# A change to a kernel

A Trainium2 kernel in raw Bass. Each change is traced through the code before it is run; then its result is given, and at the end why.

## The inputs

From the reference program:

~~~python
D_MODEL = 1024
BATCH = 1
SEQ = 512
DEPTH = 1
HEAD_DIM = 64
NSA_HEADS = 8
NSA_KV_HEADS = 2
NSA_REP = NSA_HEADS // NSA_KV_HEADS
CMP_LEN = 32
CMP_STRIDE = 16
CMP_HID = 256
SEL_LEN = 64
SEL_TOPN = 16
WINDOW = 512
SEL_FORCE = 1e4
MLA_HEADS = 8
Q_LORA = 256
KV_LORA = 128
QK_NOPE = 64
QK_ROPE = 32
V_DIM = 64
ROPE_THETA = 10000.0
N_BUCKETS = 32
MAX_DISTANCE = 2048
PEER_HEADS = 8
PEER_NKEYS = 128
PEER_EXPERTS = PEER_NKEYS * PEER_NKEYS
PEER_QDIM = 256
PEER_TOPK = 16
PEER_CHUNK = 128
Q_BLOCK = 128
EPS = 1e-6
NEG = -1e30
NSA_WIDTH = NSA_HEADS * HEAD_DIM
MLA_WIDTH = MLA_HEADS * V_DIM
KV_WIDTH = NSA_KV_HEADS * HEAD_DIM
IN_SIZES = (NSA_WIDTH,) + (KV_WIDTH,) * 6 + (3 * NSA_HEADS, Q_LORA, KV_LORA, QK_ROPE)
IN_TOTAL = NSA_WIDTH + 6 * KV_WIDTH + 3 * NSA_HEADS + Q_LORA + KV_LORA + QK_ROPE
kernel_name = "hymba_nsa_mla_peer_block"
_drawn_inputs = setup_inputs
def setup_inputs(seed: int = 0) -> dict:
    key = jax.random.key(seed)
    k = jax.random.split(key, 26)
    L = DEPTH
    def nrm(kk, shape, scale):
        return jax.random.normal(kk, shape, jnp.float32) * scale
    def gain(kk, shape):
        return 1.0 + 0.05 * jax.random.normal(kk, shape, jnp.float32)
    positions = (jnp.arange(SEQ, dtype=jnp.int32)[None, :]
                 + jax.random.randint(k[1], (BATCH, 1), 0, 4096, dtype=jnp.int32))
    return {
        "x": nrm(k[0], (BATCH, SEQ, D_MODEL), 1.0),
        "positions": positions,
        "norm1_g": gain(k[2], (L, D_MODEL)),
        "w_in": nrm(k[3], (L, D_MODEL, IN_TOTAL), D_MODEL ** -0.5),
        "cmp_pos": nrm(k[4], (L, CMP_LEN, HEAD_DIM), 0.1),
        "cmp_k_w1": nrm(k[5], (L, CMP_LEN * HEAD_DIM, CMP_HID), (CMP_LEN * HEAD_DIM) ** -0.5),
        "cmp_k_w2": nrm(k[6], (L, CMP_HID, HEAD_DIM), CMP_HID ** -0.5),
        "cmp_v_w1": nrm(k[7], (L, CMP_LEN * HEAD_DIM, CMP_HID), (CMP_LEN * HEAD_DIM) ** -0.5),
        "cmp_v_w2": nrm(k[8], (L, CMP_HID, HEAD_DIM), CMP_HID ** -0.5),
        "t5_bias": nrm(k[9], (N_BUCKETS, NSA_HEADS), 0.5),
        "q_norm_g": gain(k[10], (L, Q_LORA)),
        "w_q_up": nrm(k[11], (L, Q_LORA, MLA_HEADS * (QK_NOPE + QK_ROPE)), Q_LORA ** -0.5),
        "kv_norm_g": gain(k[12], (L, KV_LORA)),
        "w_kv_up": nrm(k[13], (L, KV_LORA, MLA_HEADS * (QK_NOPE + V_DIM)), KV_LORA ** -0.5),
        "grp_norm_nsa": gain(k[14], (L, NSA_WIDTH)),
        "grp_norm_mla": gain(k[15], (L, MLA_WIDTH)),
        "w_out": nrm(k[16], (L, NSA_WIDTH + MLA_WIDTH, D_MODEL), (NSA_WIDTH + MLA_WIDTH) ** -0.5),
        "norm2_g": gain(k[17], (L, D_MODEL)),
        "peer_wq": nrm(k[18], (L, D_MODEL, PEER_HEADS * PEER_QDIM), D_MODEL ** -0.5),
        "peer_keys1": nrm(k[19], (L, PEER_NKEYS, PEER_QDIM // 2), (PEER_QDIM // 2) ** -0.5),
        "peer_keys2": nrm(k[20], (L, PEER_NKEYS, PEER_QDIM // 2), (PEER_QDIM // 2) ** -0.5),
        "peer_u": nrm(k[21], (L, PEER_EXPERTS, D_MODEL), D_MODEL ** -0.5),
        "peer_v": nrm(k[22], (L, PEER_EXPERTS, D_MODEL), PEER_HEADS ** -0.5),
        "final_g": gain(k[23], (D_MODEL,)),
    }
def setup_inputs(seed=0):
    import zlib
    import numpy as np
    out = dict(_drawn_inputs(seed))
    spreads = {}
    factors = {}
    for name, (base, spread) in spreads.items():
        noise = np.random.default_rng([zlib.crc32(name.encode()), seed]).standard_normal(out[name].shape)
        drawn = base * np.exp(spread * noise) if base else spread * noise
        out[name] = jnp.asarray(drawn.astype(out[name].dtype))
    for name, factor in factors.items():
        out[name] = (out[name] * factor).astype(out[name].dtype)
    return out
~~~

## The kernel

This version passes the check below. Parts that the changes do not touch are left out, as marked.

~~~python
from contextlib import ExitStack
import numpy as np
import concourse.bass as bass
from concourse import mybir
F32 = mybir.dt.float32
F32R = mybir.dt.float32r
BF16 = mybir.dt.bfloat16
I32 = mybir.dt.int32
U32 = mybir.dt.uint32
ALU = mybir.AluOpType
ACT = mybir.ActivationFunctionType
X = mybir.AxisListType.X
P = 128
D = 1024
S = 512
QT = S // P
KD = D // P
DH = 64
# ... lines 19 to 33 left out
R_CQ, R_CKV, R_VS, R_VW, R_KR, R_G = 0, 256, 384, 512, 640, 672
# ... lines 35 to 39 left out
NKEYS = 128
TOPK = 16
PH = 8
GT = QT - 1
DT = GT * P
SLOTS = PH * TOPK
# ... lines 46 to 52 left out
class Region:
    def __init__(self, nc, start, end):
        self.nc, self.at, self.end = nc, start, end
    def take(self, name, shape, dt=F32):
        size = int(np.prod(shape[1:])) * (2 if dt == BF16 else 4)
        tensor = self.nc.alloc_sbuf_tensor_at(name, shape, dt, offset=self.at)
        self.at += (size + 31) // 32 * 32
        assert self.at <= self.end, (name, self.at, self.end)
        return tensor
# ... lines 62 to 69 left out
def project(nc, io, m, psum):
    with ExitStack() as ctx:
        sb = m.scratch().take
        m.spent = []
        def sem(name):
            m.spent.append(ctx.enter_context(nc.semaphore(name)))
            return m.spent[-1]
# ... lines 77 to 190 left out
        def _(act):
# ... lines 192 to 196 left out
            def split(i):
                w = ROW_W if i < C0 else D
                act.wait_ge(w_in[i % 2], 16 * (i // 2 + 1))
                if i >= 2:
                    act.wait_ge(tile_mm, i - 1)
                act.activation(w_hi[:, i % 2, 0:w], w_raw[:, i % 2, 0:w], ACT.Copy).then_inc(whi_ok, 1)
# ... lines 203 to 277 left out
        def _(dve):
# ... lines 279 to 283 left out
            def split(i):
                w = ROW_W if i < C0 else D
                dve.wait_ge(whi_ok, i + 1)
                dve.tensor_tensor(w_lo[:, i % 2, 0:w], w_raw[:, i % 2, 0:w], w_hi[:, i % 2, 0:w].bitcast(F32),
                                  ALU.subtract).then_inc(wlo_ok, 1)
            dve.memset(t5x[BUCKETS:BUCKETS + 1, :], NEG).then_inc(neg_ok, 1)
            for t in range(QT):
# ... lines 291 to 295 left out
                dve.tensor_scalar(stat[:, 1, t:t + 1], stat[:, 0, t:t + 1], 1.0 / D, EPS, ALU.mult, ALU.add).then_inc(x_var, 1)
# ... lines 297 to 300 left out
                dve.tensor_scalar(scale[:, t, :], m.eye[:, :], stat[:, 3, t:t + 1], None, ALU.mult).then_inc(x_dg, 1)
# ... lines 302 to 304 left out
            for k in range(KD):
                dve.wait_ge(hhi_ok, k + 1)
                dve.scalar_tensor_tensor(out=h_lo[:, k, :], in0=psum[:, k, :], scalar=g1[:, k:k + 1],
                                         in1=h_hi[:, k, :].bitcast(F32), op0=ALU.mult, op1=ALU.subtract).then_inc(h_ok, 1)
# ... lines 309 to 314 left out
            def angles():
# ... lines 316 to 320 left out
                dve.tensor_scalar(turns[:, 0, :], a, 1 / (2 * np.pi), None, ALU.mult).then_inc(step, 1)
# ... lines 322 to 332 left out
            def norms():
# ... lines 334 to 336 left out
                for t in range(QT):
                    dve.tensor_scalar(lat[:, t, 0:256], m.rows[:, t, R_CQ:R_CKV], m.lstat[:, 2, t:t + 1], None, ALU.mult)
                    dve.tensor_scalar(lat[:, t, 256:384], m.rows[:, t, R_CKV:R_VS], m.lstat[:, 2, QT + t:QT + t + 1],
                                      None, ALU.mult).then_inc(lat_ok, 1)
            def rotate_keys():
# ... lines 342 to 344 left out
                for n, (xx, tt) in enumerate(((k1, cos), (k2, sin), (k1, sin), (k2, cos))):
                    dve.tensor_tensor(kpart[:, n], xx, tt, ALU.mult).then_inc(step, 1)
# ... lines 347 to 350 left out
            def rotate_queries(t):
# ... lines 352 to 355 left out
                for n, (xx, tt) in enumerate(((q1, cos_t), (q2, sin_t), (q1, sin_t), (q2, cos_t))):
                    dve.tensor_tensor(part[:, n, t], xx, tt, ALU.mult).then_inc(step, 1)
# ... lines 358 to 362 left out
            def blocks():
                dve.wait_ge(pair_ok, 128)
                for c in range(2):
                    for g in range(GROUPS):
                        raw = pairs[:, c, g, :]
                        raw = bass.AP(tensor=raw.tensor, offset=raw.offset,
# ... lines 369 to 371 left out
            for j in range(N_COLS):
                if j % 2 == 1:
# ... lines 374 to 377 left out
                    else:
                        dve.tensor_scalar(m.qT[:, j - C_Q, :], psum[:, j, :], NSA_SCALE, None, ALU.mult).then_inc(cols_v, 1)
# ... lines 380 to 431 left out
        def _(pe):
# ... lines 433 to 447 left out
            for k in range(KD):
                pe.wait_ge(wlo_ok, k + 1)
                for t in range(QT):
                    ts = slice(t * P, (t + 1) * P)
                    for b, (lo, hi) in enumerate(((0, S), (S, ROW_W))):
                        for n, (h, w) in enumerate(((h_hi, w_hi), (h_hi, w_lo), (h_lo, w_hi))):
                            mm = pe.matmul(psum[:, 2 * t + b, 0:hi - lo], h[:, k, ts], w[:, k % 2, lo:hi],
                                           start=(k == 0 and n == 0), stop=(k == KD - 1 and n == 2),
                                           skip_group_check=True)
# ... lines 457 to 459 left out
            for j in range(N_COLS):
# ... lines 461 to 464 left out
                hi = w_hi[:, i % 2, :].rearrange("p (k n) -> p k n", k=KD)
                lo = w_lo[:, i % 2, :].rearrange("p (k n) -> p k n", k=KD)
                product3(pe, psum[:, j, :], hi, lo, h_hi, h_lo).then_inc(tile_mm, 1)
# ... lines 468 to 537 left out
def attend(nc, io, m, psum):
# ... lines 539 to 548 left out
    with ExitStack() as ctx:
        sb = m.scratch().take
        def sem(name):
            return ctx.enter_context(nc.semaphore(name))
# ... lines 553 to 564 left out
        t_mm, t_v, t_a, v_mm = sem("t_mm"), sem("t_v"), sem("t_a"), sem("v_mm")
# ... lines 566 to 581 left out
        def copy_out(eng, u):
            i, b, g = units[u]
            eng.wait_ge(t_mm, u + 1)
# ... lines 585 to 596 left out
            else:
                nc.scalar.activation(dst, src, ACT.Copy).then_inc(t_a, 1)
# ... lines 599 to 605 left out
        def _(pe):
# ... lines 607 to 624 left out
            def turn(u):
# ... lines 626 to 636 left out
                mm.then_inc(t_mm, 1)
            def values(u):
# ... lines 639 to 654 left out
                for n in range(i + 1):
                    for k, h in enumerate(heads):
                        if b < 3:
                            lo = (R_VS, R_VW)[b - 1] + h // half * DH
# ... lines 659 to 675 left out
        def _(act):
            for s in range(n_units + DRAIN + 1):
                if s < n_units:
                    i, b, h = units[s]
                    act.wait_ge(s_in, s + 1)
                    if s >= RING:
                        act.wait_ge(t_mm, s - RING + 1)
# ... lines 683 to 690 left out
                if s > DRAIN and s - DRAIN - 1 in finish:
# ... lines 692 to 697 left out
                    act.activation(m.o_hi[:, 4 * c:4 * c + 4, i * P:(i + 1) * P],
                                   og[:, o % 2, :].rearrange("p (k n) -> p k n", k=4), ACT.Copy).then_inc(ohi_ok, 1)
# ... lines 700 to 716 left out
        def _(dve):
# ... lines 718 to 722 left out
            def factor(u):
                i, b, h = units[u]
                dve.wait_ge(e_ok, u + 1)
                gate = m.gate[:, i, :].rearrange("p (h b) -> p b h", b=3)
# ... lines 727 to 735 left out
                if u >= RING:
                    dve.wait_ge(t_mm, u - RING + 1)
# ... lines 738 to 741 left out
            dve.tensor_scalar(gate0, gate0, m.seen[:, 0:1], None, ALU.mult).then_inc(seen_ok, 1)
            dve.wait_ge(seen_ok, 1)
            for s in range(n_units + DRAIN + 1):
                if s < n_units:
# ... lines 746 to 751 left out
                    if b == 0:
# ... lines 753 to 758 left out
                        dve.tensor_tensor(out, out, top[:, s, :].unsqueeze(2).to_broadcast([P, 4, N_CMP]),
                                          ALU.subtract).then_inc(s_in, 1)
# ... lines 761 to 782 left out
def output(nc, io, m, psum):
    with ExitStack() as ctx:
        sb = m.scratch().take
        def sem(name):
            return ctx.enter_context(nc.semaphore(name))
# ... lines 788 to 799 left out
        y_sq, y_var, y_std, y_rs, y_dg, yT_mm, hi_ok, lo_ok = (
            sem("y_sq"), sem("y_var"), sem("y_std"), sem("y_rs"), sem("y_dg"), sem("yT_mm"), sem("hi_ok"), sem("lo_ok"))
# ... lines 802 to 804 left out
        def _(sp):
# ... lines 806 to 812 left out
            for t in range(QT):
                sp.wait_ge(y_ok, 2 * QT + 2 * t + 2)
                sp.dma_start(io.x2.rearrange("(t p) d -> t p d", p=P)[t], m.x[:, t, :]).then_inc(x2_out, 16)
# ... lines 816 to 820 left out
        def _(act):
            def split(k):
                act.wait_ge(m.wo_in[k % 2], 16 * (k // 2 + 1))
                act.activation(w_hi[:, k, :], m.wo_raw[:, k % 2, :], ACT.Copy).then_inc(wh_ok, 1)
# ... lines 825 to 837 left out
            for c in range(2):
                act.wait_ge(m.wq_in[c], 16)
                act.activation(m.wq_hi[:, c].rearrange("p k n -> p (k n)"), m.wq_raw[:, c].rearrange("p k n -> p (k n)"),
                               ACT.Copy).then_inc(m.wqhi_ok, 1)
            for k in range(KD):
                act.wait_ge(yT_mm, k + 1)
                act.activation(m.h_hi[:, k, :], psum[:, k, :], ACT.Copy, scale=m.gain[:, 1, k:k + 1]).then_inc(hi_ok, 1)
        @block.vector
        def _(dve):
            def split(k):
                dve.wait_ge(wh_ok, k + 1)
                dve.tensor_tensor(w_lo[:, k, :], m.wo_raw[:, k % 2, :], w_hi[:, k, :].bitcast(F32), ALU.subtract
                                  ).then_inc(wl_ok, 1)
            split(0)
            dve.wait_ge(g_mm, 1)
            dve.tensor_scalar(stat[:, 1, :], psum[:, 7, 0:2 * QT], 1.0 / NSA_W, EPS, ALU.mult, ALU.add).then_inc(g_var, 1)
# ... lines 854 to 859 left out
            for c in range(2):
                for j, (t, b) in enumerate(banks):
# ... lines 862 to 865 left out
                    dve.scalar_tensor_tensor(out=xs, in0=psum[:, j, :], scalar=stat[:, 3, 2 * t + c:2 * t + c + 1],
                                             in1=xs, op0=ALU.mult, op1=ALU.add).then_inc(y_ok, 1)
# ... lines 868 to 877 left out
            dve.scalar_tensor_tensor(out=m.h_tok[:, :], in0=m.x[:, GT, :], scalar=stat2[:, 3, GT:GT + 1],
                                     in1=g2_row[:, :], op0=ALU.mult, op1=ALU.mult).then_inc(m.htok_ok, 1)
# ... lines 880 to 884 left out
            for k in range(KD):
                dve.wait_ge(hi_ok, k + 1)
                dve.scalar_tensor_tensor(out=m.h_lo[:, k, :], in0=psum[:, k, :], scalar=m.gain[:, 1, k:k + 1],
                                         in1=m.h_hi[:, k, :].bitcast(F32), op0=ALU.mult, op1=ALU.subtract
                                         ).then_inc(lo_ok, 1)
        @block.tensor
        def _(pe):
            def product(j, k, start, stop):
                t, b = banks[j]
                ts, bs = slice(t * P, (t + 1) * P), slice(b * S, (b + 1) * S)
                for n, (o, w) in enumerate(((m.o_hi, w_hi), (m.o_hi, w_lo), (m.o_lo, w_hi))):
                    mm = pe.matmul(psum[:, j, :], o[:, k, ts], w[:, k, bs],
                                   start=(start and n == 0), stop=(stop and n == 2), skip_group_check=True)
                return mm
# ... lines 899 to 932 left out
def peer_score(m, t, h, c):
    part, at = {GT: (m.ps_early, 0), 0: (m.ps_early, 1), 1: (m.ps_late, 0), 2: (m.ps_late, 1)}[t]
# ... lines 935 to 985 left out
def peer_scores(nc, io, m, psum):
    with ExitStack() as ctx:
        def sem(name):
            return ctx.enter_context(nc.semaphore(name))
        raw, keys = m.wq_raw, m.keys
        hi = m.wq_hi
        lo = m.wq_lo
        qp = m.qp
        keys_in, raw_in = m.keys_in, m.wq_in
        hi_ok, lo_ok = m.wqhi_ok, m.wqlo_ok
# ... lines 996 to 1005 left out
        def _(sp):
            for c in range(2):
                sp.dma_start(m.u_raw[:, c], io.uT[c]).then_inc(m.u_in[c], 16)
            with sp.Fori(1, rounds) as h:
                for c in range(2):
                    sp.wait_ge(lo_ok, 2 * h - 1 + c)
# ... lines 1012 to 1014 left out
        def _(act):
            def split(h, c):
                act.wait_ge(raw_in[c], 16 * h + 16)
                act.activation(hi[:, c].rearrange("p k n -> p (k n)"), raw[:, c].rearrange("p k n -> p (k n)"),
                               ACT.Copy).then_inc(hi_ok, 1)
            def queries(h, c):
                act.wait_ge(q_mm, 2 * h + 1 + c)
                act.activation(qp[:, c, :], psum[:, c, :], ACT.Copy).then_inc(q_ok, 1)
# ... lines 1023 to 1029 left out
        def _(dve):
            def split(h, c):
                dve.wait_ge(hi_ok, 2 * h + 1 + c)
                dve.tensor_tensor(lo[:, c].rearrange("p k n -> p (k n)"), raw[:, c].rearrange("p k n -> p (k n)"),
                                  hi[:, c].rearrange("p k n -> p (k n)").bitcast(F32), ALU.subtract).then_inc(lo_ok, 1)
# ... lines 1035 to 1051 left out
        def _(pe):
            def turn(h, first):
                for c in range(2):
                    pe.wait_ge(lo_ok, 2 * h + 1 + c)
                    if not first:
                        pe.wait_ge(q_ok, 2 * h - 1 + c)
                    product3(pe, psum[:, c, :], hi[:, c], lo[:, c], m.h_hi, m.h_lo).then_inc(q_mm, 1)
# ... lines 1059 to 1070 left out
N_TILES = NKEYS
ROUNDS = N_TILES // 2
QUAD = 4
CHUNK = P
CHUNKS = DT // CHUNK
QUADS = CHUNK // QUAD
U_BUFS = 4
U_RING = 7
V_RING = 5
ORDER = (0, 2, 1)
WHOLE = 56
PART = 32
# ... lines 1083 to 1089 stand in the diff
def quad_tile(q):
    if q < SPARSER:
        return FIRST_QUAD + q * (DENSER - FIRST_QUAD) // SPARSER
    return DENSER + (q - SPARSER) // 2
TURN_AT = tuple(quad_tile(ch * QUADS) - 1 for ch in range(CHUNKS))
DOTS_AT = ((TURN_AT[0], EARLY_DOTS), (WHOLE, 78), (ROUTED_AT[1], 82), (DENSER, SLOTS))
# ... lines 1096 to 1099 left out
def quads_of(i):
    return [q for q in range(CHUNKS * QUADS) if quad_tile(q) == i]
# ... lines 1102 to 1108 left out
def gates_of(io, first, count):
# ... lines 1110 to 1116 left out
def experts(nc, io, m, psum):
    with ExitStack() as ctx:
        sb = m.scratch().take
        def sem(name):
            return ctx.enter_context(nc.semaphore(name))
        hi = sb("u_hi", [P, 2, KD, P], F32R)
        lo = sb("u_lo", [P, 2, KD, P], F32R)
        act_out = sb("act_out", [P, 2, DT])
        raw_in = m.u_in + [sem("u_in2"), sem("u_in3")]
        hi_ok, a_mm, a_ok = sem("uhi_ok"), sem("a_mm"), sem("a_ok")
        lo_ok = sem("ulo_ok")
        a_out, w_out = m.a_out, m.w_out
        r_step, routed_ok, g_exp, g_norm, slot_mm, slots_ok = (
            sem("r_step"), sem("routed_ok"), sem("g_exp"), sem("g_norm"), sem("slot_mm"), sem("slots_ok"))
        hot_ok, is1_ok, w_mm, w_ok = sem("hot_ok"), sem("is1_ok"), sem("w_mm"), sem("w_ok")
        iota_ok = sem("iota_ok")
        eid_ok, dot_ok, sact_ok, coef_ok = sem("eid_ok"), sem("dot_ok"), sem("sact_ok"), sem("coef_ok")
        ug_in = [sem(f"ug_in{k}") for k in range(U_RING)]
        block = ctx.enter_context(nc.Block())
        own = slice(SLOTS, 2 * SLOTS)
        def raw(i):
# ... lines 1138 to 1140 left out
        def _(sp):
            def load(i):
# ... lines 1143 to 1145 left out
                elif j is not None:
                    sp.wait_ge(lo_ok, j - WHOLE + 1)
                sp.dma_start(raw(i), io.uT[i]).then_inc(raw_in[u_buf(i)], 16)
            def store(i):
                sp.wait_ge(a_ok, i + 1)
                sp.dma_start(io.acts[i], act_out[:, i % 2, :]).then_inc(a_out[i % 2], 16)
            load(2)
            for i in range(N_TILES):
                if i + 3 < N_TILES:
                    load(i + 3)
                if i == N_TILES - 2:
                    for c in range(2):
                        sp.wait_ge(lo_ok, N_TILES - 6 + c - WHOLE + 1)
                        sp.dma_start(m.v_first[:, c, :, DT:S],
                                     io.v[c * P:(c + 1) * P, :].rearrange("p (k n) -> p k n", k=KD)
                                     ).then_inc(m.v_in[c], 16)
                        sp.wait_ge(a_out[c], 16)
                        sp.wait_ge(dot_ok, SLOTS)
                        sp.dma_start(m.acts_in[:, c, :], io.acts[c]).then_inc(m.a_in[c], 16)
                    for part in range(PARTS):
# ... lines 1166 to 1171 stand in the diff
                      allow_small_or_imprecise_dtypes=True).then_inc(iota_ok, 1)
            pool.iota(m.iota_pairs[:, :, :], pattern=[[2, NKEYS // 2], [1, 2]], base=0, channel_multiplier=0,
                      allow_small_or_imprecise_dtypes=True).then_inc(iota_ok, 1)
            pool.wait_ge(eid_ok, 1)
            for s in range(SLOTS):
                k = s % U_RING
                if s >= U_RING:
                    pool.wait_ge(dot_ok, s - U_RING + 1)
# ... lines 1180 to 1183 left out
        def _(act):
            def split(i):
                act.wait_ge(raw_in[u_buf(i)], 16 * u_loads(i))
                act.activation(hi[:, i % 2], raw(i), ACT.Copy).then_inc(hi_ok, 1)
            def gelu(i):
                c = i % 2
                if i >= 2:
                    act.wait_ge(a_out[c], 16 * (i // 2))
                act.activation(act_out[:, c, :], psum[:, c, 0:DT], ACT.Gelu).then_inc(a_ok, 1)
            def soften(n, first, count):
                act.wait_ge(routed_ok, n)
                cols = slice(first * SLOTS, (first + count) * SLOTS)
                act.activation(m.routed[:, 2, cols], m.routed[:, 2, cols], ACT.Exp).then_inc(g_exp, 1)
            def evict(q):
                ch, n = divmod(q, QUADS)
                act.wait_ge(w_mm, q + 1)
                part, j = divmod(n, PART_QUADS)
                if ch == 1 and j == 0:
                    act.wait_ge(w_out[part], 16)
                if ch == 2 and n == 2 * PART_QUADS:
                    act.wait_ge(dot_ok, SLOTS)
# ... lines 1205 to 1213 stand in the diff
                if i + 3 in TURN_AT[1:]:
                    soften(2 + TURN_AT.index(i + 3), 1, 1)
                for q in quads_of(i):
                    evict(q)
                    if q < QUADS and (q + 1) % PART_QUADS == 0:
# ... lines 1219 to 1226 stand in the diff
            link = chain.link
            def pick(part):
                cpos = m.cpos[:, :, :].rearrange("p h k -> p (h k)")
                cols = slice(part * SLOTS, (part + 1) * SLOTS)
                row, col = m.rcf[:, 0, :], m.rcf[:, 1, :]
                over, first, far, near = (m.decode[:, n, :] for n in range(4))
                dve.tensor_scalar(m.rc[:, 0, :], cpos, 3, None, ALU.logical_shift_right)
                dve.tensor_copy(m.wheref[:, :, :, :], m.where[:, :, :, :].rearrange("p c h k -> p c (h k)").unsqueeze(3
                                ).to_broadcast([P, 2, SLOTS, 2]))
                link(dve.tensor_scalar(m.rc[:, 1, :], cpos, 7, None, ALU.bitwise_and))
                link(dve.tensor_copy(m.rcf[:, :, :], m.rc[:, :, :]))
                dve.tensor_scalar(first, row, 1.0, 8.0, ALU.is_equal, ALU.mult)
                dve.tensor_scalar(far, row, -1.0, 0.0, ALU.add, ALU.max)
                link(dve.scalar_tensor_tensor(out=near, in0=row, scalar=8.0, in1=col, op0=ALU.mult, op1=ALU.add))
                link(dve.tensor_scalar(over, near, -float(WIDE_TO), 0.0, ALU.add, ALU.max))
                dve.tensor_tensor(m.rcb[:, 0, :], far, over, ALU.add)
                link(dve.tensor_tensor(near, col, over, ALU.subtract))
                link(dve.tensor_tensor(m.rcb[:, 1, :], near, first, ALU.add))
# ... lines 1245 to 1258 left out
                dve.tensor_tensor(m.routed[:, 2, cols].rearrange("p (h k) -> p h k", h=PH), m.ctop[:, :, :],
                                  m.ctop[:, :, 0:1].to_broadcast([P, PH, TOPK]), ALU.subtract).then_inc(routed_ok, 1)
# ... lines 1261 to 1266 left out
            def gate_rows(ch):
                dve.wait_ge(g_exp, ch + 1)
                normalise(1, m.routed[:, 2, own]).then_inc(g_norm, 1)
                if ch == 0:
                    link(normalise(0, m.sgate[:, :]))
            def slots(ch):
                dve.wait_ge(slot_mm, ch + 1)
                if ch:
                    dve.wait_ge(hot_ok, ch * QUADS)
# ... lines 1276 to 1289 left out
            def dot(s):
                k = s % U_RING
                dve.wait_ge(ug_in[k], 16 * (s // U_RING) + 16)
                dve.tensor_tensor_reduce(m.u_rows[:, k, :], m.u_rows[:, k, :], m.h_tok[:, :], 1.0, 0.0,
                                         ALU.mult, ALU.add, m.sdot[:, s:s + 1]).then_inc(dot_ok, 1)
            def rest(i):
                dve.wait_ge(hi_ok, i - WHOLE + 1)
                if i == WHOLE:
                    dve.wait_ge(a_mm, WHOLE)
                dve.tensor_tensor(lo[:, i % 2], raw(i), hi[:, i % 2].bitcast(F32), ALU.subtract).then_inc(lo_ok, 1)
# ... lines 1300 to 1330 left out
            for i in range(TURN_AT[0] - 1, N_TILES):
                if i >= WHOLE:
# ... lines 1333 to 1335 left out
                if i in TURN_AT:
                    slots(TURN_AT.index(i))
# ... lines 1338 to 1342 left out
                            pick(1)
                if i == TURN_AT[1] + 1:
                    pick(1)
                while i >= TURN_AT[0] and s < due(DOTS_AT, i):
                    dot(s)
                    s += 1
# ... lines 1349 to 1354 stand in the diff
        @block.tensor
        def _(pe):
            def tile(i):
                c = i % 2
                if i < WHOLE:
                    pe.wait_ge(raw_in[u_buf(i)], 16 * u_loads(i))
                else:
                    pe.wait_ge(lo_ok, i - WHOLE + 1)
                if i >= 2:
                    pe.wait_ge(a_ok, i - 1)
                if i < WHOLE:
                    for k in range(KD):
                        mm = pe.matmul(psum[:, c, 0:DT], raw(i)[:, k, :], m.h_raw[:, k, :], start=(k == 0), stop=(k == KD - 1))
                else:
                    mm = product3(pe, psum[:, c, 0:DT], hi[:, c], lo[:, c], m.h_hi[:, :, 0:DT], m.h_lo[:, :, 0:DT])
                mm.then_inc(a_mm, 1)
            def turn(ch):
# ... lines 1372 to 1374 left out
                for n in range(3):
                    mm = pe.transpose(psum[:, 4, n * P:(n + 1) * P], m.routed[:, n, own], m.eye[:, :])
                mm.then_inc(slot_mm, 1)
            def gates(q):
                if q >= 2:
                    pe.wait_ge(w_ok, q - 1)
# ... lines 1381 to 1386 left out
            pe.wait_ge(m.hraw_ok, 1)
            for i in range(N_TILES):
                if i in TURN_AT:
                    turn(TURN_AT.index(i))
                tile(i)
# ... lines 1392 to 1397 stand in the diff
    first = max(GROUP * g - 2, 0)
    return first, min(GROUP * g + 2, N_TILES) - first
def combine(nc, io, m, psum):
    with ExitStack() as ctx:
# ... lines 1402 to 1415 stand in the diff
        fg = early.take("final_gain", [P, D])
        gates = Region(nc, shared, early.at).take("gates", [P, 2, PARTS, GROUP, PART])
        v_rows = [early.take(f"v_rows{k}", [P, D]) for k in range(3)]
        v_rows += [sb(f"v_rows{k}", [P, D]) for k in range(3, V_RING)]
# ... lines 1420 to 1428 stand in the diff
            sem("tile_mm"), sem("f_add"), sem("f_sq"), sem("f_var"), sem("f_std"), sem("f_rs"), sem("f_ok"), sem("f_out"))
        rest_in, fg_in = sem("rest_in"), sem("fg_in")
        block = ctx.enter_context(nc.Block())
        order = [GT] + list(range(GT))
        x2_dram = io.x2.rearrange("(t p) d -> p t d", p=P)
        @block.sync
# ... lines 1435 to 1442 stand in the diff
                first, count = group_tiles(g)
                if g >= 3:
                    sp.wait_ge(wa_ok, sum(group_tiles(g - 2)))
                sp.dma_start(gates[:, g % 2, :, 0:count, :], gates_of(io, first, count)).then_inc(g_in[g % 2], 16)
            for c in range(2):
                sp.wait_ge(vlo_ok[c], 1)
            load_gates(1)
            sp.dma_start(x2[:, GT, :], x2_dram[:, GT, :]).then_inc(x2_in, 16)
            for c in range(2):
                sp.wait_ge(m.a_out[c], 16 * ROUNDS)
            for j in range(2, N_TILES):
# ... lines 1454 to 1461 stand in the diff
                sp.wait_ge(f_ok, i + 1)
                sp.dma_start(io.out.rearrange("(t p) d -> t p d", p=P)[t], x2[:, t, :]).then_inc(f_out, 16)
            sp.wait_ge(f_out, 16 * QT)
        @block.gpsimd
        def _(pool):
            def gather(s):
                k = s % V_RING
                if s >= V_RING:
                    pool.wait_ge(acc_ok, s - V_RING + 1)
# ... lines 1471 to 1473 left out
            for c in range(2):
                pool.wait_ge(vlo_ok[c], 1)
                pool.wait_ge(m.a_out[c], 16 * ROUNDS)
            for s in range(SLOTS):
                gather(s)
        @block.scalar
        def _(act):
            def split(r, c, first=False):
                act.wait_ge(v_in[c], 16 * r + 16)
                if first:
                    act.activation(hi[:, c, :].rearrange("p (k n) -> p k n", k=KD), m.v_first[:, c, :, DT:S],
                                   ACT.Copy).then_inc(vhi_ok, 1)
                else:
                    act.wait_ge(o_mm, 2 * r - 1 + c)
# ... lines 1488 to 1494 stand in the diff
                    split(r, c)
            for i, t in enumerate(order):
                act.wait_ge(f_add, i + 1)
                if i:
                    act.wait_ge(f_sq, i)
                else:
                    act.wait_ge(vlo_ok[0], ROUNDS)
                act.activation(junk, x2[:, t, :], ACT.Square, accum_out=stat[:, 0, t:t + 1]).then_inc(f_sq, 1)
                act.wait_ge(f_var, i + 1)
# ... lines 1504 to 1510 stand in the diff
                dve.wait_ge(g_in[g % 2], 16 * (g // 2) + 16)
                gate = m.gates_in[:, :, j, :] if g == 0 else gates[:, g % 2, :, j - group_tiles(g)[0], :]
# ... lines 1513 to 1529 stand in the diff
                k = s % V_RING
                dve.wait_ge(vg_in[k], 16 * (s // V_RING) + 16)
                if s:
                    dve.wait_ge(acc_ok, s)
                else:
# ... lines 1535 to 1546 stand in the diff
                xt = x2[:, t, :].rearrange("p (b n) -> p b n", b=2)
                dve.tensor_tensor(xt, psum[:, 2 * t:2 * t + 2, :], xt, ALU.add).then_inc(f_add, 1)
            for i, t in enumerate(order):
                if i + 1 < QT:
                    add(order[i + 1])
                dve.wait_ge(f_sq, i + 1)
                dve.tensor_scalar(stat[:, 1, t:t + 1], stat[:, 0, t:t + 1], 1.0 / D, EPS, ALU.mult, ALU.add
                                  ).then_inc(f_var, 1)
                dve.wait_ge(f_std, i + 1)
                dve.reciprocal(stat[:, 3, t:t + 1], stat[:, 2, t:t + 1]).then_inc(f_rs, 1)
                dve.wait_ge(f_rs, i + 1)
                dve.scalar_tensor_tensor(out=x2[:, t, :], in0=x2[:, t, :], scalar=stat[:, 3, t:t + 1], in1=fg[:, :],
# ... lines 1559 to 1585 stand in the diff
    base = (nc.sbuf_base + 63) // 64 * 64
    end = nc.sbuf_usable_end
    shared = base + 1 * KB + 64
    late = shared + 32 * KB
    rows = late + 16 * KB
    rest = rows + 16 * KB
    top = Region(nc, base, shared)
    m.eye = top.take("eye", [P, P])
    m.sgate = top.take("sgate", [P, SLOTS])
    m.early = lambda: Region(nc, shared, late)
    m.late = lambda: Region(nc, late, rows)
    m.x = Region(nc, rows, rest).take("x_rows", [P, QT, D])
    kept = Region(nc, rest, end)
# ... lines 1599 to 1606 left out
    m.gate = kept.take("gate", [P, QT, 3 * HEADS])
# ... lines 1608 to 1619 left out
    last = Region(nc, tail, end)
# ... lines 1621 to 1624 left out
    with ExitStack() as own:
        psum = own.enter_context(nc.psum_tensor("psum", [P, 8, S], F32))
        m.wq_in = [own.enter_context(nc.semaphore("wq_in0")), own.enter_context(nc.semaphore("wq_in1"))]
        m.u_in = [own.enter_context(nc.semaphore("u_in0")), own.enter_context(nc.semaphore("u_in1"))]
        m.keys_in = own.enter_context(nc.semaphore("keys_in"))
        m.gain_in = own.enter_context(nc.semaphore("gain_in"))
        m.wo_in = [own.enter_context(nc.semaphore("wo_in0")), own.enter_context(nc.semaphore("wo_in1"))]
        m.b_out, m.b_rep = own.enter_context(nc.semaphore("b_out")), own.enter_context(nc.semaphore("b_rep"))
        m.b_tile, m.pair_ok = own.enter_context(nc.semaphore("b_tile")), own.enter_context(nc.semaphore("pair_ok"))
        m.scratch = lambda: Region(nc, kept.at, end)
# ... lines 1635 to 1638 left out
        m.scratch = lambda: Region(nc, attend_free, tail)
# ... lines 1640 to 1644 left out
        m.v_first = m.early().take("v_first", [P, 2, KD, S])
        dense_at = late
        after = late + 2 * NKEYS * CHUNK * 4
        first = Region(nc, after, tail)
# ... lines 1649 to 1652 left out
        m.htok_ok = own.enter_context(nc.semaphore("htok_ok"))
        m.scratch = lambda: Region(nc, rest, after)
# ... lines 1655 to 1659 left out
        m.wqhi_ok = own.enter_context(nc.semaphore("wqhi_ok"))
        m.wqlo_ok = own.enter_context(nc.semaphore("wqlo_ok"))
        output(nc, io, m, psum)
        m.dense = Region(nc, dense_at, after).take("dense", [P, 2, PARTS, NKEYS, PART])
        before = Region(nc, dense_at, dense_at + 32 * KB)
# ... lines 1665 to 1686 left out
        u_at = end // 32 * 32 - 8 * KB
        act_bytes, h_bytes = 2 * DT * 4, KD * DT * 4
        m.u_raw = Region(nc, u_at, end).take("u_raw", [P, 2, KD, P])
        m.hraw_ok = own.enter_context(nc.semaphore("hraw_ok"))
        m.h_raw = Region(nc, u_at - act_bytes - h_bytes, u_at - act_bytes).take("h_raw", [P, KD, DT])
        assert first.at <= u_at - act_bytes - h_bytes
        peer_scores(nc, io, m, psum)
        slots = Region(nc, work, u_at)
        m.eid = slots.take("eid", [P, SLOTS], U32)
        m.sdot = slots.take("sdot", [P, SLOTS])
        m.sact = m.sdot
        m.coef = m.sdot
        kept_to = slots.at
        m.slot_key = slots.take("slot_key", [P, 2, CHUNK, 2], BF16)
        m.slot_gate = slots.take("slot_gate", [P, 3, CHUNK, 2], BF16)
        m.iota_pairs = slots.take("iota_pairs", [P, NKEYS // 2, 2], BF16)
        m.is1 = slots.take("is1", [P, 2, QUAD, NKEYS], BF16)
        m.hot2 = slots.take("hot2", [P, 2, QUAD, NKEYS], BF16)
        m.hot1 = slots.take("hot1", [P, 2, 3, QUAD, NKEYS], BF16)
        ahead = Region(nc, after, work)
        m.acts_in = ahead.take("acts_in", [P, 2, DT])
        m.gates_in = ahead.take("gates_in", [P, PARTS, 2, PART])
        m.a_out = [own.enter_context(nc.semaphore("a_out0")), own.enter_context(nc.semaphore("a_out1"))]
        m.w_out = [own.enter_context(nc.semaphore(f"w_out{part}")) for part in range(PARTS)]
# ... lines 1711 to 1720 stand in the diff
    d = np.maximum(dist, 1).astype(np.float32)
    exact = BUCKETS // 2
    large = exact + (np.log(d / exact) / np.float32(np.log(2048 / exact)) * (BUCKETS - exact)).astype(np.int32)
    bucket = np.where(dist < exact, np.maximum(dist, 0), np.minimum(large, BUCKETS - 1))
    bucket = np.where(dist < 0, BUCKETS, bucket)
    return (np.arange(BUCKETS + 1)[:, None] == bucket[None, :]).astype(np.float32)
def layout(inputs):
# ... lines 1728 to 1737 left out
    cuts = np.split(a["w_in"][0], np.cumsum(sizes)[:-1], axis=1)
# ... lines 1739 to 1770 left out
class Dram:
    def __init__(self, nc, arrays):
        def given(name):
            a = arrays[name]
            return nc.dram_tensor(name, a.shape, mybir.dt.from_np(a.dtype), kind="ExternalInput").ap()
        def scratch(name, shape):
# ... lines 1777 to 1803 left out
        self.x2 = scratch("x2", (S, D))
        self.acts = scratch("acts", (NKEYS, P, DT))
# ... lines 1806 to 1815 left out
~~~

## The check

Each version is built for the chip and then run in the instruction-level simulator with its race detector on. The run must end, and the outputs must be finite and agree with the reference within bounds. A version can fail by a data race, a semaphore race, a deadlock, NaN or inf, wrong values, a read of memory that it has not written, or a refusal by the build. The simulator fills memory that was never written with NaN and refuses most reads of bytes that still belong to an earlier tile.

## Change 1, to the kernel above

~~~diff
--- before.py
+++ after.py
@@ -1083,7 +1083,7 @@
 PARTS = CHUNK // PART
 PART_QUADS = PART // QUAD
 FIRST_QUAD = 17
-DENSER = 108
+DENSER = 106
 SPARSER = 56
 EARLY_DOTS = 6
 ROUTED_AT = (42, 67)
@@ -1166,6 +1166,11 @@
                         sp.wait_ge(w_out[part], 16)
                     sp.dma_start(m.gates_in[:, :, :, :], gates_of(io, 0, 2)).then_inc(m.g_in[0], 16)
                 store(i)
+            for c in range(2):
+                sp.wait_ge(lo_ok, N_TILES - 2 + c - WHOLE + 1)
+                sp.dma_start(m.v_raw[:, c, :], io.v[(2 + c) * P:(3 + c) * P, :]).then_inc(m.v_in[c], 16)
+            sp.wait_ge(m.wa_ok, 1)
+            sp.dma_start(m.acts_in[:, 0, :], io.acts[2]).then_inc(m.a_in[0], 16)
         @block.gpsimd
         def _(pool):
             pool.iota(m.iota[:, :, :], pattern=[[1, TOPK], [0, TOPK]], base=0, channel_multiplier=0,
@@ -1205,9 +1210,18 @@
                 act.activation(m.dense[:, chunk_at(ORDER[ch]), part, :, j * QUAD:(j + 1) * QUAD].rearrange("p a t -> p t a"),
                                psum[:, 2 + q % 2, :].rearrange("p (t a) -> p t a", t=QUAD), ACT.Copy).then_inc(w_ok, 1)
             for i in range(N_TILES):
+                if i == N_TILES - 1:
+                    act.wait_ge(m.wa_ok, 1)
+                    act.activation(m.wa_hi[:, 0, :], m.wa[:, 0, :], ACT.Copy).then_inc(m.wahi_ok, 1)
+                    act.wait_ge(dot_ok, SLOTS)
+                    act.activation(m.sact[:, :], m.sdot[:, :], ACT.Gelu).then_inc(sact_ok, 1)
                 act.wait_ge(a_mm, i + 1)
                 if WHOLE - 2 <= i < N_TILES - 2:
                     split(i + 2)
+                if i == N_TILES - 2:
+                    act.wait_ge(m.v_in[0], 16)
+                    act.activation(m.v_hi[:, 0, :].rearrange("p (k n) -> p k n", k=KD), m.v_first[:, 0, :, DT:S],
+                                   ACT.Copy).then_inc(m.vhi_ok, 1)
                 gelu(i)
                 if i == TURN_AT[0] - 3:
                     soften(2, 0, 2)
@@ -1219,8 +1233,6 @@
                         part = q // PART_QUADS
                         act.wait_ge(w_ok, q + 1)
                         act.dma_start(io.gates[part], m.dense[:, chunk_at(ORDER[0]), part]).then_inc(w_out[part], 16)
-            act.wait_ge(dot_ok, SLOTS)
-            act.activation(m.sact[:, :], m.sdot[:, :], ACT.Gelu).then_inc(sact_ok, 1)
         @block.vector
         def _(dve):
             chain = Chain(dve, r_step, m.pause)
@@ -1349,6 +1361,18 @@
                 if i + 1 in TURN_AT:
                     gate_rows(TURN_AT.index(i + 1))
             assert s == SLOTS and step == [PAIRS * ROUTE_STEPS] * 2
+            dve.wait_ge(m.vhi_ok, 1)
+            dve.tensor_tensor(m.v_lo[:, 0, :].rearrange("p (k n) -> p k n", k=KD), m.v_first[:, 0, :, DT:S],
+                              m.v_hi[:, 0, :].bitcast(F32).rearrange("p (k n) -> p k n", k=KD), ALU.subtract
+                              ).then_inc(m.vlo_ok[0], 1)
+            dve.wait_ge(w_ok, CHUNKS * QUADS)
+            dve.wait_ge(m.a_in[0], 16)
+            dve.wait_ge(m.g_in[0], 16)
+            weigh(dve, m, 0, m.gates_in[:, :, 0, :]).then_inc(m.wa_ok, 1)
+            dve.wait_ge(m.wahi_ok, 1)
+            dve.wait_ge(a_out[0], 16 * ROUNDS)
+            dve.tensor_tensor(m.wa_lo[:, 0, :], m.wa[:, 0, :], m.wa_hi[:, 0, :].bitcast(F32), ALU.subtract
+                              ).then_inc(m.walo_ok, 1)
             dve.wait_ge(sact_ok, 1)
             dve.tensor_tensor(m.coef[:, :], m.sact[:, :], m.sgate[:, :], ALU.mult).then_inc(coef_ok, 1)
             dve.wait_ge(coef_ok, 1)
@@ -1392,6 +1416,14 @@
                 for q in quads_of(i):
                     gates(q)
 GROUP = 4
+X2_AT = (N_TILES // 4, N_TILES // 2, 3 * N_TILES // 4)
+def weigh(dve, m, j, gate):
+    c = j % 2
+    dve.tensor_tensor(m.wa[:, c, 0:CHUNK].rearrange("p (q t) -> p q t", t=PART),
+                      m.acts_in[:, c, 0:CHUNK].rearrange("p (q t) -> p q t", t=PART), gate, ALU.mult)
+    return dve.tensor_tensor(m.wa[:, c, CHUNK:DT].rearrange("p (o q t) -> p o q t", o=2, t=PART),
+                             m.acts_in[:, c, CHUNK:DT].rearrange("p (o q t) -> p o q t", o=2, t=PART),
+                             m.dense[:, :, :, j, :], ALU.mult)
 def group_of(j):
     return (j + 2) // GROUP
 def group_tiles(g):
@@ -1402,14 +1434,10 @@
         sb = m.scratch().take
         def sem(name):
             return ctx.enter_context(nc.semaphore(name))
-        hi = sb("v_hi", [P, 2, D], F32R)
-        lo = sb("v_lo", [P, 2, D], F32R)
+        hi, lo, raw = m.v_hi, m.v_lo, m.v_raw
         acts = m.acts_in
-        wa = sb("wa", [P, 2, DT])
-        wa_hi = sb("wa_hi", [P, 2, DT], F32R)
-        wa_lo = sb("wa_lo", [P, 2, DT], F32R)
+        wa, wa_hi, wa_lo = m.wa, m.wa_hi, m.wa_lo
         stat = sb("fstat", [P, 4, QT])
-        raw = sb("v_raw", [P, 2, D])
         early = m.early()
         x2 = early.take("x2_back", [P, QT, D])
         shared = early.at
@@ -1420,9 +1448,8 @@
         junk = raw[:, 0, :]
         v_in, x2_in = m.v_in, sem("x2_in")
         a_in, g_in = m.a_in, m.g_in
-        vhi_ok, wa_ok, wahi_ok, walo_ok, o_mm = (
-            sem("vhi_ok"), sem("wa_ok"), sem("wahi_ok"), sem("walo_ok"), sem("o2_mm"))
-        vlo_ok = [sem("vlo_ok0"), sem("vlo_ok1")]
+        vhi_ok, wa_ok, wahi_ok, walo_ok, vlo_ok = m.vhi_ok, m.wa_ok, m.wahi_ok, m.walo_ok, m.vlo_ok
+        o_mm = sem("o2_mm")
         vg_in = [sem(f"vg_in{k}") for k in range(V_RING)]
         acc_ok = sem("acc_ok")
         t_mm, f_add, f_sq, f_var, f_std, f_rs, f_ok, f_out = (
@@ -1435,8 +1462,11 @@
         def _(sp):
             def load(j):
                 c = j % 2
-                sp.wait_ge(vlo_ok[c], j // 2)
-                sp.dma_start(raw[:, c, :], io.v[j * P:(j + 1) * P, :]).then_inc(v_in[c], 16)
+                if j >= 4:
+                    sp.wait_ge(vlo_ok[c], j // 2)
+                    sp.dma_start(raw[:, c, :], io.v[j * P:(j + 1) * P, :]).then_inc(v_in[c], 16)
+                if j == 2:
+                    return
                 sp.wait_ge(wa_ok, j - 1)
                 sp.dma_start(acts[:, c, :], io.acts[j]).then_inc(a_in[c], 16)
             def load_gates(g):
@@ -1454,8 +1484,9 @@
                 load(j)
                 if j % GROUP == 0:
                     load_gates(j // GROUP + 1)
-                if j == N_TILES // 2:
-                    sp.dma_start(x2[:, 0:GT, :], x2_dram[:, 0:GT, :]).then_inc(rest_in, 16)
+                if j in X2_AT:
+                    t = X2_AT.index(j)
+                    sp.dma_start(x2[:, t, :], x2_dram[:, t, :]).then_inc(rest_in, 16)
             sp.wait_ge(wa_ok, N_TILES)
             sp.dma_start(fg[:, :], io.final_g.partition_broadcast(P)).then_inc(fg_in, 16)
             for i, t in enumerate(order):
@@ -1488,7 +1519,6 @@
                     act.activation(hi[:, c, :], raw[:, c, :], ACT.Copy).then_inc(vhi_ok, 1)
                 act.wait_ge(wa_ok, 2 * r + 1 + c)
                 act.activation(wa_hi[:, c, :], wa[:, c, :], ACT.Copy).then_inc(wahi_ok, 1)
-            split(0, 0, True)
             split(0, 1, True)
             with act.Fori(1, ROUNDS) as r:
                 for c in range(2):
@@ -1504,7 +1534,7 @@
                 act.activation(stat[:, 2, t:t + 1], stat[:, 1, t:t + 1], ACT.Sqrt).then_inc(f_std, 1)
         @block.vector
         def _(dve):
-            def weigh(j):
+            def ready(j):
                 c = j % 2
                 g = group_of(j)
                 dve.wait_ge(a_in[c], 16 * (j // 2) + 16)
@@ -1513,17 +1543,15 @@
                 if j >= 2:
                     dve.wait_ge(walo_ok, j - 1)
                     dve.wait_ge(wahi_ok, j - 1)
-                dve.tensor_tensor(wa[:, c, 0:CHUNK].rearrange("p (q t) -> p q t", t=PART),
-                                  acts[:, c, 0:CHUNK].rearrange("p (q t) -> p q t", t=PART), gate, ALU.mult)
-                dve.tensor_tensor(wa[:, c, CHUNK:DT].rearrange("p (o q t) -> p o q t", o=2, t=PART),
-                                  acts[:, c, CHUNK:DT].rearrange("p (o q t) -> p o q t", o=2, t=PART),
-                                  m.dense[:, :, :, j, :], ALU.mult).then_inc(wa_ok, 1)
+                weigh(dve, m, j, gate).then_inc(wa_ok, 1)
                 dve.wait_ge(vhi_ok, j + 1)
                 src = m.v_first[:, c, :, DT:S] if j < 2 else raw[:, c, :].rearrange("p (k n) -> p k n", k=KD)
                 dve.tensor_tensor(lo[:, c, :].rearrange("p (k n) -> p k n", k=KD), src,
                                   hi[:, c, :].bitcast(F32).rearrange("p (k n) -> p k n", k=KD), ALU.subtract
                                   ).then_inc(vlo_ok[c], 1)
                 dve.wait_ge(wahi_ok, j + 1)
+                if j == 1:
+                    dve.wait_ge(m.a_out[1], 16 * ROUNDS)
                 dve.tensor_tensor(wa_lo[:, c, :], wa[:, c, :], wa_hi[:, c, :].bitcast(F32), ALU.subtract
                                   ).then_inc(walo_ok, 1)
             def accumulate(s):
@@ -1535,12 +1563,11 @@
                     dve.wait_ge(x2_in, 16)
                 return dve.scalar_tensor_tensor(out=x2[:, GT, :], in0=v_rows[k][:, :], scalar=m.coef[:, s:s + 1],
                                                 in1=x2[:, GT, :], op0=ALU.mult, op1=ALU.add)
-            for j in range(N_TILES):
-                weigh(j)
-                if j:
-                    accumulate(j - 1).then_inc(acc_ok, 1)
+            for j in range(1, N_TILES):
+                ready(j)
+                accumulate(j - 1).then_inc(acc_ok, 1)
             accumulate(SLOTS - 1).then_inc(f_add, 1)
-            dve.wait_ge(rest_in, 16)
+            dve.wait_ge(rest_in, 16 * GT)
             dve.wait_ge(fg_in, 16)
             def add(t):
                 dve.wait_ge(t_mm, t + 1)
@@ -1559,27 +1586,35 @@
                                          op0=ALU.mult, op1=ALU.mult).then_inc(f_ok, 1)
         @block.tensor
         def _(pe):
-            def tile(r, c, first=False, last=False):
+            def product(c, t, first=False, last=False):
+                ts = slice(t * P, (t + 1) * P)
+                for b in range(2):
+                    bs = slice(b * S, (b + 1) * S)
+                    for n, (w, v) in enumerate(((wa_hi, hi), (wa_hi, lo), (wa_lo, hi))):
+                        mm = pe.matmul(psum[:, 2 * t + b, :], w[:, c, ts], v[:, c, bs],
+                                       start=(first and n == 0), stop=(last and n == 2), skip_group_check=True)
+                return mm
+            def given(r, c):
                 pe.wait_ge(vlo_ok[c], r + 1)
                 pe.wait_ge(walo_ok, 2 * r + 1 + c)
+            def tile(r, c, first=False):
+                given(r, c)
                 for t in range(GT):
-                    ts = slice(t * P, (t + 1) * P)
-                    for b in range(2):
-                        bs = slice(b * S, (b + 1) * S)
-                        for n, (w, v) in enumerate(((wa_hi, hi), (wa_hi, lo), (wa_lo, hi))):
-                            mm = pe.matmul(psum[:, 2 * t + b, :], w[:, c, ts], v[:, c, bs],
-                                           start=(first and n == 0), stop=(last and n == 2), skip_group_check=True)
-                    if last:
-                        mm.then_inc(t_mm, 1)
-                if not last:
-                    mm.then_inc(o_mm, 1)
+                    mm = product(c, t, first)
+                mm.then_inc(o_mm, 1)
             tile(0, 0, first=True)
             tile(0, 1)
             with pe.Fori(1, ROUNDS - 1) as r:
                 for c in range(2):
                     tile(r, c)
-            tile(ROUNDS - 1, 0)
-            tile(ROUNDS - 1, 1, last=True)
+            given(ROUNDS - 1, 0)
+            product(0, 0)
+            product(0, 1)
+            given(ROUNDS - 1, 1)
+            product(1, 0, last=True).then_inc(t_mm, 1)
+            product(0, 2)
+            product(1, 1, last=True).then_inc(t_mm, 1)
+            product(1, 2, last=True).then_inc(t_mm, 1)
 def hymba_peer_layer(nc, io):
     KB = 1024
     m = Memory()
@@ -1711,10 +1746,22 @@
         m.a_in = [own.enter_context(nc.semaphore("a_in0")), own.enter_context(nc.semaphore("a_in1"))]
         m.g_in = [own.enter_context(nc.semaphore("g_in0")), own.enter_context(nc.semaphore("g_in1"))]
         m.v_in = [own.enter_context(nc.semaphore("v_in0")), own.enter_context(nc.semaphore("v_in1"))]
-        assert slots.at <= u_at - act_bytes - 16 * KB
-        m.scratch = lambda: Region(nc, u_at - act_bytes - 16 * KB, u_at)
+        split_at = u_at - act_bytes - 16 * KB
+        assert slots.at <= split_at
+        split = Region(nc, split_at, u_at - act_bytes)
+        m.v_hi = split.take("v_hi", [P, 2, D], F32R)
+        m.v_lo = split.take("v_lo", [P, 2, D], F32R)
+        m.v_raw = Region(nc, u_at, end).take("v_raw", [P, 2, D])
+        weighed = Region(nc, kept_to, split_at)
+        m.wa = weighed.take("wa", [P, 2, DT])
+        m.wa_hi = weighed.take("wa_hi", [P, 2, DT], F32R)
+        m.wa_lo = Region(nc, u_at - act_bytes, u_at).take("wa_lo", [P, 2, DT], F32R)
+        m.vhi_ok, m.wa_ok = own.enter_context(nc.semaphore("vhi_ok")), own.enter_context(nc.semaphore("wa_ok"))
+        m.wahi_ok, m.walo_ok = own.enter_context(nc.semaphore("wahi_ok")), own.enter_context(nc.semaphore("walo_ok"))
+        m.vlo_ok = [own.enter_context(nc.semaphore("vlo_ok0")), own.enter_context(nc.semaphore("vlo_ok1"))]
+        m.scratch = lambda: Region(nc, split_at, u_at)
         experts(nc, io, m, psum)
-        m.scratch = lambda: Region(nc, kept_to, end)
+        m.scratch = lambda: Region(nc, weighed.at, split_at)
         combine(nc, io, m, psum)
 def bucket_onehot():
     dist = S - 1 - np.arange(BIAS_L)
~~~

### Trace

1. The hunks in order.
   - `DENSER` goes from 108 to 106, which moves `quad_tile`, `TURN_AT` and `DOTS_AT`.
   - The SP tail in `experts` adds two `v_raw` loads on `m.v_in[c]` and `io.acts[2]` on `m.a_in[0]`.
   - Act gains `wa_hi[:,0]` and the `sact` Gelu at i=127, and `v_hi[:,0]` at i=126. The old tail is removed.
   - The DVE tail adds `v_lo[:,0]`, `weigh` 0 and `wa_lo[:,0]`.
   - `X2_AT` and a shared `weigh` are added.
   - `combine` takes `hi, lo, raw, wa*` and their semaphores from `m`. Its SP `load` skips raw for j<4, and `x2[:, 0:GT]` comes in three DMAs.
   - Act drops `split(0,0)`. DVE starts at j=1 and gains an `a_out[1]` wait. PE reorders the last round.
   - The layout places `v_hi/v_lo` at `split_at`, `v_raw` at `u_at`, `wa/wa_hi` at `kept_to` and `wa_lo` over `act_out`.

2. Can act at i=127 hold up the evictions that DVE needs? `act.wait_ge(m.wa_ok, 1)` needs `dve.wait_ge(w_ok, CHUNKS * QUADS)` = 96. Quad 95 lies at 106 + 39//2 = 125, and act evicts it at i=125, before i=127. With 108 it would have been 127 and a cycle. At 106 there is none.

3. `TURN_AT`: quad 32 gives 17 + 2848//56 = 67, so 66. Quad 64 gives 106 + 4 = 110, so 109. The values are (16, 66, 109). Act softens at i=13, 63 and 106. `pick(1)` now runs at i=67, which equals `ROUTED_AT[1]`. Is routing complete there? The routing loop is printed only in part, and its inner `pick(1)` stands before the one at 67; `due` is left out. A schedule that reaches its total at its named tile fits. The slots of turn 1 were read at i=66, so the `own` columns are free.

4. Act i=126: `v_hi[:,0]` lies on `u_hi[:,0]` (4096 bytes). Act has just passed `a_mm >= 127`, so tile 126 has consumed it, and `split(i+2)` does not run at 126. Its `v_in[0] >= 16` comes from SP at i=126, whose prior `store(125)` needs `a_ok` 126, given by act at 125. No cycle. `v_lo[:,0]` follows `vhi_ok >= 1`, hence the same matmul.

5. DVE tail. `wa` (3072 bytes at `kept_to`) covers `slot_key` 1024, `slot_gate` 1536, `iota_pairs` 256 and 256 bytes of `is1`. `wa_hi` covers more of `is1` and `hot2`. PE readers are finished through w_ok=96. `acts_in` and `gates_in` are waited for by `a_in[0] >= 16` and `g_in[0] >= 16`. `wa_lo[:,0]` lies on `act_out[:,0]`; `a_out[0] >= 1024` means that store 126 has landed. Store 126 needs `a_ok` 127, which act gives before i=127. Act then takes wa_ok=1, `dot_ok`, and a_mm=128. The chain ends.

6. SP tail, v_raw over u_raw: the waits are lo_ok 71 and 72, for tiles 126 and 127. The `u_buf` lines are left out; the `N_TILES - 6 + c` wait used for buffers in `v_first` implies that the last four tiles sit in `u_raw`. Both readers of those bytes precede `lo_ok`. The bytes are free.

7. The semaphores of these DMAs. Can a second load be in flight while a wait for the first one's 16 is pending?
   - `a_in[0]`: SP first takes `m.wa_ok >= 1`, which follows DVE's `a_in[0] >= 16`. Ordered.
   - `v_in[0]`: act waits for 16 before `gelu(126)`, and SP's `store(127)` waits for `a_ok` 128. Ordered.
   - `v_in[1]`: the first DMA (`m.v_first[:, 1, :, DT:S]`) is issued by SP at i=126. The second, `m.v_raw[:, 1, :]`, is issued after lo_ok 72 and store 127. No experts instruction waits for `v_in[1]`. The first wait is in `combine`, `split(0, 1, True)`: `act.wait_ge(v_in[c], 16 * r + 16)` = 16.

8. Does anything else order them? Before, `load(3)` began with `sp.wait_ge(vlo_ok[c], j // 2)`, i.e. vlo_ok[1] >= 1, behind act's v_in[1] wait. That wait now applies only to j >= 4. The intervening waits, `a_out[1]`, `dot_ok`, `w_out`, `a_ok` and `lo_ok`, are not signals of the first `v_in[1]` DMA. DVE's g_in[0] wait concerns a later DMA of the same queue, and its passage reaches SP through wa_ok, wa_hi and `gelu(127)`. In "DMA: Bandwidth & Descriptors" the Trainium skill says that completion is not FIFO per issuing engine, though a strongly ordered increment follows earlier writes of its own SDMA engine. If both transfers use all 16, hardware might order them by that chance. No semaphore edge states it. The same page warns that two DMAs in flight on one semaphore can meet a wait before the first has landed. So act's wait for 16 can be met by a mixture of increments.

9. Does the block end remove it? The code waits for `m.a_out[c]` in the next block, so outstanding DMAs cross the boundary. An engine barrier does not order the two transfers' completions, and the second is issued before it anyway.

10. PSUM: PE's `tile(0,0)` writes banks 0 to 5 while `gelu(127)` reads bank 1, and PE's given values now come from the earlier block. Engine order rests on the block boundary. The printed lines do not show its code. It remains a smaller doubt.

11. Space: the old printed takes are 8192·2 + 9216 + 64 + 8192 + 8192 = 42048 from `kept_to`. New: 6144 + 64 + 8192 = 14400 below `split_at`, then 16384 + 3072 + 8192 = 27648. The sum is 42048, so it fits where the old one did, `u_at` being `end` rounded down to 32, less 8 KB.

12. `combine` counts: vhi_ok begins at 1, and `split(0,1)` makes 2. `o_mm` reaches 126, and act's greatest wait is 2·63−1+1 = 126. `wa_lo[:,1]` waits for `a_out[1]` 1024. `rest_in` is waited for only at its total, 48. The last PE round covers each of the three t for both c, and `t_mm` rises in order 0, 1, 2, as `add` needs. `x2` and `v_rows` still wait for both `vlo_ok`. These hold.

13. Weighing: the deadlock candidates close. The fault left is the unordered second increment on `m.v_in[1]` against act's wait for 16, visible to a race detector whatever the values. The `pick(1)` timing and PSUM boundary are lesser doubts. The forecast is a semaphore race; a detector that credits queue order would let the version pass.

Verdict before the run: it fails with a semaphore race (chance of passing: 33 in 100).

### Result

The version passed the check.

## Why change 1 passed

A near version failed with a data race:

~~~text
RaceCondition: Single-core race (core 0)
WRITE(wa_lo_5325) without proper synchronization with prior op READ(act_out_5328) that updates a_out1 to 1024, but this WRITE only waited on a_out1 >= 1008. The prior op is SDMA packets on HWDGE queue of SP (qSPDynamicHW) engines 0,1,2,3,4,5,6,7,8,9,10,11,12,13,14,15 (#323 on engine 0).
Prior Instruction I-5852 :  SP DMACopy wait:S[a_ok]>=128 out=[dt.float32@acts_set+6242304:[[384, 128], [1, 384]]] in=[dt.float32@act_out_5328_set+384:[[768, 128], [1, 384]]] queue=qSPDynamicHW mode=Copy oob_is_err=True cce_op=AluOpType.bypass single_packet=False ant_dge_precooked=True  update:S[a_out1]+=16
[cut]
~~~

From that version to this one:

~~~diff
--- before.py
+++ after.py
@@ -1551,4 +1551,6 @@
                                   ).then_inc(vlo_ok[c], 1)
                 dve.wait_ge(wahi_ok, j + 1)
+                if j == 1:
+                    dve.wait_ge(m.a_out[1], 16 * ROUNDS)
                 dve.tensor_tensor(wa_lo[:, c, :], wa[:, c, :], wa_hi[:, c, :].bitcast(F32), ALU.subtract
                                   ).then_inc(walo_ok, 1)
~~~

The easiest place to break was `wa_lo[:, 1, :]`. The layout now places it with `m.wa_lo = Region(nc, u_at - act_bytes, u_at)`, over `act_out`. The last store of the experts block, `store(127)`, still reads `act_out[:, 1, :]` by DMA, and nothing in that block waits for it to end.

In `ready(1)` the line that keeps it right is `dve.wait_ge(m.a_out[1], 16 * ROUNDS)`, which is 1024: all 64 odd stores have landed. The twin for slot 0 is `dve.wait_ge(a_out[0], 16 * ROUNDS)` before the first `wa_lo` write.

The near version lacks exactly the two lines for `j == 1`. Its message names the write of `wa_lo` against the read of `act_out` by I-5852, the copy that waits for `a_ok>=128` and raises `a_out1` to 1024. The write was covered only to 1008. That matches `gelu(127)`, whose wait is `16 * (i // 2)` = 1008. SP's own wait for 1024 in `combine` holds back later SP loads, but `ready(1)` uses the `a_in[1]` load already issued in experts, so DVE does not inherit it.

The rule comes from the message: a compute write over bytes that a DMA reads must be ordered after that DMA's completion, and a wait for a smaller count on its semaphore does not show it.

The trace in hindsight. Steps 8 and 13 went wrong. Step 8 called the order on `m.v_in[1]` a "chance" and said that no semaphore edge states it. Yet it had traced the edge: DVE's `dve.wait_ge(m.g_in[0], 16)`, then `wa_ok`, then act's `act.wait_ge(m.wa_ok, 1)` before `gelu(127)`, then `a_ok` 128 for `store(127)`, then the second `v_in[1]` load.

The `gates_in` DMA is issued after the first `v_in[1]` load. The DMA page says that an increment lands only after every earlier write from its SDMA engine, across queues. If both DMAs use all 16 engines (likely with 128 partitions; `gates_of` is left out), the full `g_in[0]` count shows the first load landed before the second is issued. The warning about two DMAs in flight on one semaphore then does not apply. The pass also shows that the checker raised nothing there; on a chip this is not run.

Step 12 gave the `a_out[1]` wait one clause, without the 1008 that would remain without it. The smaller doubts in steps 3 and 10 caused no failure in the passing version.

To carry over. When a buffer is moved onto one that an earlier block's last DMA still reads, compare the first writer's wait with that DMA's final count for each slot. Before calling two DMAs on one semaphore concurrent, follow the waits between their issues, including the full count of a later DMA of the same queue on the same 16 engines.
